# A change to a kernel

A Trainium2 kernel in raw Bass. Each change is traced through the code before it is run; then its result is given, and at the end why.

## The inputs

From the reference program:

~~~python
D_MODEL = 1024
BATCH = 1
SEQ = 512
DEPTH = 2
N_A_LAYERS = DEPTH // 2
N_B_LAYERS = DEPTH - N_A_LAYERS
MLSTM_HEADS = 8
MLSTM_QK_DIM = D_MODEL // 2 // MLSTM_HEADS
MLSTM_V_DIM = D_MODEL // MLSTM_HEADS
MLSTM_CHUNK = 64
MLSTM_SPLITS = [MLSTM_HEADS * MLSTM_QK_DIM, MLSTM_HEADS * MLSTM_QK_DIM, MLSTM_HEADS * MLSTM_V_DIM,
                MLSTM_HEADS * MLSTM_V_DIM, MLSTM_HEADS, MLSTM_HEADS]
MLSTM_IN = sum(MLSTM_SPLITS)
FOX_HEADS = 16
FOX_HEAD_DIM = D_MODEL // FOX_HEADS
FOX_BLOCK = 128
D_FF = 2816
CONV_WIDTH = 3
EPS = 1e-6
GRID_W = 64
CTX_LEN = 256
CHUNK = 128
A_GROUPS = 4
A_W = D_MODEL // 2
A_GROUP_DIM = A_W // A_GROUPS
B_HEAD_DIM = 64
B_W = D_MODEL // 2
B_HEADS = B_W // B_HEAD_DIM
WIN_H = 8
WIN_W = 16
MIX_IN = 2 * A_W + 3 * B_W
MIX_OUT = A_W + B_W
CONV_K = 31
CONV_W = D_MODEL
FFN = 4 * D_MODEL
N_EVEN = (DEPTH + 1) // 2
N_ODD = DEPTH // 2
NEG = -1e30
_drawn_inputs = setup_inputs
def setup_inputs(seed=0):
    out = dict(first_inputs(seed))
    for name, value in second_inputs(seed + 1).items():
        if name != "x":
            out[name + "_2"] = value
    return out
def setup_inputs(seed=0):
    import zlib
    import numpy as np
    out = dict(_drawn_inputs(seed))
    spreads = {}
    factors = {'ctx_2': 7.063,
     'c_ctx_2': 3.069,
     'norm_g_2': 3.366,
     'ln_v_g_2': 8.0,
     'b_sp_2': 7.914,
     'rpb_2': 64.0,
     'b_pw1_2': 35.934,
     'b_dw_2': 26.412,
     'ln_c_g_2': 41.724,
     'ln_c_b_2': 64.0,
     'b_pw2_2': 64.0}
    for name, (base, spread) in spreads.items():
        noise = np.random.default_rng([zlib.crc32(name.encode()), seed]).standard_normal(out[name].shape)
        drawn = base * np.exp(spread * noise) if base else spread * noise
        out[name] = __import__('jax').numpy.asarray(drawn.astype(out[name].dtype))
    for name, factor in factors.items():
        out[name] = (out[name] * factor).astype(out[name].dtype)
    return out
~~~

## The kernel

This version passes the check below. Parts that the changes do not touch are left out, as marked.

~~~python
from contextlib import ExitStack
import concourse.bass as bass
from concourse import mybir
ALU = mybir.AluOpType
ACT = mybir.ActivationFunctionType
AX = mybir.AxisListType
F32 = mybir.dt.float32
F32R = mybir.dt.float32r
P = 128
T = 512
TB = T // P
D = 1024
DT = D // P
CTX = 256
EPS = 1e-6
LN_EXP = "natural_log_exp_and_others"
EXP_TANH = "exp_and_others"
NEG = -1e30
FF1 = 2816
FF1_T = FF1 // P
FF2 = 4096
SLOTS = 4
KC = 4
# ... lines 24 to 32 stand in the diff
    ("norm_mix_pre", 16), ("norm_mix_post", 16), ("norm_ffn_pre", 16), ("norm_ffn_post", 16),
    ("mlstm_norm", 8), ("kv_norm", 8), ("ffn_conv_w", 264), ("ffn_conv_b", 88), ("norm_g_2", 32),
    ("ln_v_g_2", 4), ("b_pw1_2", 16), ("w_dw_2", 248), ("b_dw_2", 8), ("ln_c_g_2", 8), ("ln_c_b_2", 8),
    ("b_pw2_2", 8), ("final_g_2", 8), ("b_mod_2", 96), ("c_2", 8), ("c_ctx_2", 8), ("b_sp_2", 4),
]
ROW = {}
_n = 0
for _name, _rows in VECTORS:
    ROW[_name] = _n
    _n += _rows
VROWS = _n
VBLOCKS = -(-VROWS // P)
def vector_dmas():
    found = []
    for name, count in VECTORS:
        n = 0
        while n < count:
            r = ROW[name] + n
            m = min(count - n, P - r % P)
            found.append((name, n, r, m))
            n += m
    return found
FIRST_VECTORS = [found for found in vector_dmas() if found[2] < P]
OTHER_VECTORS = [found for found in vector_dmas() if found[2] >= P]
MIX_STAGES = ["m_q0", "m_k0", "m_v0", "m_o0", "m_v1", "m_o1", "m_q1", "m_k1", "m_v2", "m_o2", "m_v3", "m_o3"]
FOX_STAGES = ["x_q0", "x_g0", "x_q1", "x_g1", "x_q2", "x_g2", "x_q3", "x_g3"]
FOX_HEADS = 16
MIX_FIRST, MIX_WOVEN = MIX_STAGES[:6], MIX_STAGES[6:]
WOVEN_UNITS = [4, 4, 4, 4, 3, 3, 2, 0]
def linear_plan():
    stages = [(name, 1, 8) for name in MIX_STAGES] + [("m_out", 4, 8)]
    def ffn1(layer):
        for part, n in enumerate((8, 8, 6)):
            stages.append((f"f{layer}_up{part}", n, 8))
            stages.append((f"f{layer}_down{part}", 4, n))
    def ffn2(layer):
        for part in range(4):
# ... lines 70 to 77 left out
    stages.extend([("p_1", 8, 8), ("p_2", 4, 8)])
# ... lines 79 to 95 left out
def build(nc, a, out, consts):
    plan, chunks = linear_plan()
    with ExitStack() as ctx:
        arena = ctx.enter_context(nc.sbuf_tensor("arena", [P, 212736 // 4], F32))
        origin = 16512
        def at(name, offset, shape, dt=F32):
            return nc.alloc_sbuf_tensor_at(name, shape, dt, offset=origin + offset)
        def sem(name):
            return ctx.enter_context(nc.semaphore(name))
        K = 1024
        HP = 64
        X = at("X", 0, [P, DT, T])
        Y = at("Y", 16 * K, [P, DT, T])
        H_hi = at("H_hi", 32 * K, [P, DT, T], F32R)
        H_lo = at("H_lo", 48 * K, [P, DT, T], F32R)
# ... lines 111 to 113 left out
        hid_hi = at("hid_hi", 112 * K, [P, DT, T], F32R)
        hid_lo = at("hid_lo", 128 * K, [P, DT, T], F32R)
# ... lines 116 to 118 left out
        VT = at("VT", 184 * K + 512, [P, VBLOCKS * P])
# ... lines 120 to 160 left out
        x_tm = at("x_tm", 16 * K, [P, TB, D])
        v_rows = at("v_rows", 112 * K, [P, VBLOCKS, P])
        gate_w = [[at(f"gw{i}_{part}", base + 2 * K * j, [P, DT, width], F32R if j else F32)
# ... lines 164 to 168 left out
        mrows = at("mrows", 128 * K, [P, 7, T])
        o_tm = at("o_tm", 16 * K, [P, TB, D])
        mL = at("mL", 188 * K, [P, 2, 1280])
        mN = at("mN", 198 * K, [P, T])
        xK = at("xK", 112 * K, [P, DT, T])
        xV = at("xV", 128 * K, [P, TB, D])
        xQ = at("xQ", 144 * K, [P, DT, T])
        rows = at("rows", 144 * K, [P, 8, T])
        xL = at("xL", 160 * K, [P, 2, 10 * P])
        x_row = at("x_row", 172 * K, [16, 2, T], F32R)
        xN0 = at("xN0", 176 * K + 128, [P, 4, T])
        xN1 = [at("xN1_0", 170 * K, [P, T]), at("xN1_1", 200 * K, [P, T])]
        xPT = at("xPT", 188 * K, [P, 24 * P])
        ctx_tm = at("ctx_tm", 144 * K, [P, 2, D])
        ct = at("ct", 152 * K, [P, DT, CTX])
        ct_sq = at("ct_sq", 160 * K, [P, 2, CTX])
        g_tm = at("g_tm", 24 * K, [P, TB, 512])
        nK = at("nK", 112 * K, [P, 4, T])
        nV = at("nV", 120 * K, [P, TB, 512])
        cK = at("cK", 128 * K, [P, 4, CTX])
        cV = at("cV", 132 * K, [P, 2, 512])
        nQ = at("nQ", 136 * K, [P, 4, T])
        tbias = at("tbias", 144 * K, [P, 8, 10, 64])
        nPT = [at("nPT0", 164 * K, [P, 4, T]), at("nPT1", 176 * K + 128, [P, 4, T])]
        nVF = at("nVF", 176 * K + 128, [P, 4, T])
        nZ = at("nZ", 172 * K, [P, CTX])
        nB = at("nB", 173 * K, [P, T])
        bn_parts = at("bn_parts", 175 * K, [P, 16, 6])
        nL = [[at(f"nL{e}_{b}", where, [P, T]) for b, where in enumerate(places)]
              for e, places in enumerate(((188 * K, 190 * K, 192 * K, 194 * K), (196 * K, 198 * K, 200 * K, 173 * K)))]
        sel = at("sel", 112 * K, [P, 2, 16 * HP])
        rp = at("rp", 136 * K, [120, P])
        rm = at("rm", 137 * K, [P, 2, 8, 8])
        yp = at("yp", 112 * K, [P, 2, T + 2 * PAD])
# ... lines 203 to 208 stand in the diff
        raw_landed = [sem(f"raw_landed{i}") for i in range(SLOTS)]
        hi_done = sem("hi_done")
        lo_done = sem("lo_done")
        chunk_used = sem("chunk_used")
        pair_read = [sem(f"pair_read{p}") for p in range(2)]
        h_ready = sem("h_ready")
        h_hi = sem("h_hi")
        h_lo = sem("h_lo")
        n_sq = sem("n_sq")
        n_ss = sem("n_ss")
        n_sd = sem("n_sd")
        bank_done = sem("bank_done")
        bank_sum = sem("bank_sum")
        n_row = sem("n_row")
        r_t = sem("r_t")
        x_ready = sem("x_ready")
        x_dma = [sem(f"x_dma{i}") for i in range(2)]
        i_dma = sem("i_dma")
        v0_dma = sem("v0_dma")
        v_dma = sem("v_dma")
        x_turned = sem("x_turned")
        log_t = sem("log_t")
        log_c = sem("log_c")
        c_dma = sem("c_dma")
        cs_ready = sem("cs_ready")
        mod_landed = [sem(f"mod_landed{i}") for i in range(2)]
        mod_used = sem("mod_used")
        mod_s = sem("mod_s")
        mod_ok = sem("mod_ok")
        chain_d = sem("chain_d")
        sel_dma = [sem(f"sel_dma{i}") for i in range(2)]
        setup_p = sem("setup_p")
        setup_t = sem("setup_t")
        setup_c = sem("setup_c")
        g_dma = sem("g_dma")
        g_zero = sem("g_zero")
        g_hi = sem("g_hi")
        g_lo = sem("g_lo")
        g_mm = sem("g_mm")
        f_a = sem("f_a")
        f_d = sem("f_d")
        f_g = sem("f_g")
        f_m = sem("f_m")
        f_u = sem("f_u")
        hid_h = sem("hid_h")
        hid_l = sem("hid_l")
        root_t = sem("root_t")
        root_c = sem("root_c")
        row_a = sem("row_a")
        row_d = sem("row_d")
        row_t = sem("row_t")
        row_c = sem("row_c")
        ml = {k: sem(f"ml_{k}") for k in ("bc", "n1", "e", "s", "p", "num", "den", "ss", "z", "f", "y", "t")}
# ... lines 262 to 270 stand in the diff
        block = ctx.enter_context(nc.Block())
        vt = lambda name, t: VT[:, ROW[name] + t:ROW[name] + t + 1]
        def group_of(name, g):
            return plan[name]["group"] + g
        def wait_read(eng, name, g):
            n = group_of(name, g)
            eng.wait_ge(pair_read[n % 2], n // 2 + 1)
        def wait_all_read(eng, name):
            last = plan[name]["groups"] - 1
            wait_read(eng, name, last - 1)
            wait_read(eng, name, last)
        first_use = lambda name, g: group_of(name, g) // 2
        used_after = lambda name: 4 + 2 * group_of(name, plan[name]["groups"])
        ident4 = ident[:].unsqueeze(1).to_broadcast([P, TB, P])
        def h_ready_wait(eng, name, t):
            eng.wait_ge(h_ready, READY[name] + t + 1)
        def fill_act(act, name, ready, shift, after, n=T, after_upper=None, tiles=range(DT)):
            if after:
                act.wait_ge(chunk_used, after)
            for t in tiles:
                if t == KC and after_upper:
                    act.wait_ge(chunk_used, after_upper)
                h_ready_wait(act, name, t)
                if shift:
                    ins = act.activation(H_hi[:, t, 0:n], S[:, t % 4, 0:n], ACT.Identity, bias=shift(t))
                else:
                    ins = act.activation(H_hi[:, t, 0:n], S[:, t % 4, 0:n], ACT.Copy)
                ins.then_inc(h_hi, 1)
        def fill_dve(dve, name, produce, shift, after, n=T, after_upper=None):
            def low(t):
                if t == KC and after_upper:
                    dve.wait_ge(chunk_used, after_upper)
                dve.wait_ge(h_hi, FILL[name] + t + 1)
                if shift:
                    ins = dve.scalar_tensor_tensor(H_lo[:, t, 0:n], S[:, t % 4, 0:n], shift(t), H_hi[:, t, 0:n],
                                                   ALU.add, ALU.subtract)
                else:
                    ins = dve.tensor_tensor(H_lo[:, t, 0:n], S[:, t % 4, 0:n], H_hi[:, t, 0:n], ALU.subtract)
# ... lines 309 to 311 left out
            for t in range(DT):
# ... lines 313 to 336 left out
        def squared_banks(act, stage, name, p, g):
            for m in range(2):
# ... lines 339 to 342 left out
                one = act.activation(Y[:, 2 * g + m:2 * g + m + 1, :], G[:, 2 * p + m:2 * p + m + 1, :], ACT.Copy)
            one.then_inc(pair_read[p], 1)
# ... lines 345 to 354 left out
        def norm_act(act, name, src, ready, blocks=TB):
            i, n = NORM[name], blocks * P
            for t in range(DT if src is not None else 0):
# ... lines 358 to 365 left out
        def unscaled_act(act, name, source, weight, after):
            first = 8 * NORM[name]
            for t in range(DT):
# ... lines 369 to 386 left out
        def pre_dve(dve, name, src, gain, shift, after, blocks=TB):
            row = norm_dve(dve, name, blocks)
            n = blocks * P
            fill_dve(dve, name, lambda t, dst: dve.scalar_tensor_tensor(dst, src[:, t, 0:n], gain(t), row, ALU.mult,
                                                                        ALU.mult), shift, after, n)
        def residual_dve(dve, name, gain, between=None):
# ... lines 393 to 397 left out
            for t in range(DT):
# ... lines 399 to 485 left out
        def ffn1_dve(dve, link, layer, spare=None):
            base = HIDDEN[f"f{layer}"]
            cw = ROW["ffn_conv_w"] + 132 * layer
            for part in range(3):
                def up(i, p, g):
                    u = g + (base + 8 * part)
                    def tap(h, j):
                        w = VT[:, ds(g + (8 * part + 22 * h + cw + 44 * j), 1)]
                        k = 2 - j
                        return dve.scalar_tensor_tensor(S[:, h, k:T], SQ[:, h, 0:T - k], w, S[:, h, k:T],
                                                        ALU.mult, ALU.add)
# ... lines 497 to 503 left out
                    tap(0, 1).then_inc(f_d, 1)
                    dve.wait_ge(f_d, u * 4 + 1)
                    tap(0, 0).then_inc(f_d, 1)
                    dve.wait_ge(f_a, u * 2 + 2)
                    tap(1, 1).then_inc(f_d, 1)
                    dve.wait_ge(f_d, u * 4 + 3)
                    tap(1, 0).then_inc(f_d, 1)
# ... lines 511 to 548 left out
        def modulation_steps(dve, link, layer):
            first = 48 * layer
            for n in range(first, first + 48):
                _, block, quarter = MOD_UNITS[n]
                sums = [(0, mod_acc)] + ([(8, ctx_acc)] if layer == 0 and block < 4 else [])
                cols = slice(block * 512, block * 512 + 512)
# ... lines 555 to 557 left out
                for i, (vec, acc) in enumerate(sums):
                    if i:
                        yield
                    for kk in range(2):
                        k = 2 * quarter + kk
                        w, c = mod_w[:, n % 2, kk, :], cs[:, vec + k:vec + k + 1]
                        if k == 0:
                            one = dve.tensor_scalar(acc[:, cols], w, c, None, ALU.mult)
                        else:
                            one = dve.scalar_tensor_tensor(acc[:, cols], w, c, acc[:, cols], ALU.mult, ALU.add)
                        if kk == 0 or i < len(sums) - 1:
                            link(one)
                    if i == len(sums) - 1:
                        one.then_inc(mod_used, 1)
# ... lines 572 to 627 left out
        def mlstm_pe(pe, linear, linear_units, gate_rows, from_h, squares_behind):
# ... lines 629 to 637 left out
            def row(h):
                if h:
                    pe.wait_ge(ml["p"], 4 * h - 1)
                pe.matmul(M[:, 0, :], ident[0:8, h:h + 1].to_broadcast([8, P]), root[0:8, :], start=True,
                          stop=True).then_inc(ml["bc"], 1)
            def score(h, s, bank, col):
                hs = slice(HP * (h % 2), HP * (h % 2) + HP)
# ... lines 645 to 724 left out
        def mlstm_act(act):
            def evacuations(name):
# ... lines 727 to 734 left out
                elif name[2] == "v":
                    def out(i, p, _):
# ... lines 737 to 739 left out
                        for b in range(TB):
                            one = act.activation(mV[:, b, 2 * g:2 * g + 2, 0:P],
                                                 tokens_out(p)[:, b].rearrange("p (h n) -> p h n", h=2), ACT.Copy,
                                                 scale=token_root[:, b:b + 1])
                        one.then_inc(pair_read[p], 1)
                else:
                    def out(i, p, _):
                        for b in range(TB):
                            one = act.activation(o_tm[:, b, g * GC:g * GC + GC], tokens_out(p)[:, b], ACT.Sigmoid,
                                                 scale=token_root[:, b:b + 1])
                        one.then_inc(pair_read[p], 1)
# ... lines 751 to 769 left out
            def decays(h):
# ... lines 771 to 774 left out
                for s in range(TB):
                    part, bias = m_part(h, s), gates_T[:, 0, s, h:h + 1]
                    one = act.activation(part[:, 0:P], mN[:, s * P:s * P + P], ACT.Exp, bias=bias)
                    if s < 3:
                        one = act.activation(part[:, P:T - s * P], M[:, 0, (s + 1) * P:T], ACT.Exp, bias=bias,
                                             scale=-1.0)
                    one.then_inc(ml["e"], 1)
            def squares(h):
                act.wait_ge(ml["num"], h + 1)
                act.wait_ge(ml["den"], h + 1)
                for b in range(TB):
                    one = act.activation(m_part(h, 0)[:, b * P:b * P + P],
                                         M[:, 2 + b // 2, (b % 2) * (P + 1):(b % 2) * (P + 1) + P], ACT.Square,
                                         accum_out=stat[:, h, b:b + 1])
                one.then_inc(ml["ss"], 1)
# ... lines 790 to 828 left out
        def mlstm_dve(dve, link, spare):
# ... lines 830 to 859 left out
            dve.scalar_tensor_tensor(gates_T[:, 0], log_T[:].unsqueeze(2).to_broadcast([P, TB, 8]), -0.5,
# ... lines 861 to 865 left out
            def masked(h):
# ... lines 867 to 869 left out
                dve.tensor_tensor(mN[:].rearrange("p (b n) -> p b n", b=4),
                                  mask_st[:].unsqueeze(1).to_broadcast([P, TB, P]),
# ... lines 872 to 891 left out
            def output(h):
                dve.wait_ge(ml["f"], 2 * h + 2)
                wait_read(dve, f"m_o{h // 2}", 0)
                for b in range(TB):
                    y = o_tm[:, b, h * P:h * P + P]
                    one = dve.scalar_tensor_tensor(y, M[:, 2 + b // 2, (b % 2) * (P + 1):(b % 2) * (P + 1) + P],
                                                   n3[:, h, b:b + 1], y, ALU.mult, ALU.mult)
                one.then_inc(ml["y"], 1)
# ... lines 900 to 922 left out
        FOX_AHEAD = 4
# ... lines 924 to 929 left out
        def evacuated_by(step, each):
            done = units_by(step) if step >= 0 else FOX_AHEAD
            return sum((done >= 8 * m + 4) + (each - 1) * (done >= 8 * m + 8) for m in range(7))
# ... lines 933 to 940 left out
        def fox_pe(pe, linear, linear_units, from_h, squares_behind):
            def scores(n):
# ... lines 943 to 947 left out
                for e in range(2):
                    hs = slice(HP * e, HP * e + HP)
# ... lines 950 to 972 left out
            def row(h):
# ... lines 974 to 979 left out
                chosen = sel_x[:, h:h + 1].to_broadcast([16, P])
# ... lines 981 to 1026 left out
        def fox_act(act):
# ... lines 1028 to 1062 left out
            for t in range(KC, DT):
# ... lines 1064 to 1116 left out
        def fox_dve(dve, link):
# ... lines 1118 to 1125 left out
            def keys_out(i, p, g):
                dve.tensor_tensor(two(xK, g), G[:, 2 * p:2 * p + 2, :], root.unsqueeze(1).to_broadcast([P, 2, T]),
# ... lines 1128 to 1159 left out
            for t in range(KC, DT):
# ... lines 1161 to 1183 left out
            def masked(h):
                dve.wait_ge(fx["n0"], h + 1)
                link(dve.tensor_tensor(xN1[h % 2][:].rearrange("p (b n) -> p b n", b=4),
                                       xN0[:, h % 4, :].rearrange("p (b n) -> p b n", b=4),
                                       mask_ts[:].unsqueeze(1).to_broadcast([P, TB, P]), ALU.add))
# ... lines 1189 to 1209 left out
                        scaled(n - 1, e)
                if b == 2 and q:
                    output(q - 1)
                if b == 3 and q < FOX_PAIRS - 1:
                    masked(2 * q + 2)
                    masked(2 * q + 3)
                for _ in range(evacuated_by(n - 2, 2) - taken):
                    next(work)
                    taken += 1
                if n == WOVEN_STEPS + 1:
                    finish(work)
                for t in {27: (0, 1), 28: (2, 3), 29: (4,), 30: (5,)}.get(n, ()):
                    mixed(t)
            for e in range(2):
                scaled(FOX_STEPS - 1, e)
            mixed(6)
            output(FOX_PAIRS - 1)
            mixed(7)
        def second_loads(sp, load_stage, cols, pairs):
            w_in = a["w_in_2"][0]
            load_stage("c_k", cols(w_in, 1536))
            load_stage("c_v", cols(w_in, 2048))
            load_stage("n_u", cols(w_in, 0))
            load_stage("n_g", cols(w_in, 512))
            load_stage("n_v", cols(w_in, 2048))
            for g in range(2):
                for k, first in (("q", 1024), ("k", 1536)):
                    load_stage(f"n_{k}{g}", cols(w_in, first + GC * g))
            load_stage("n_out", cols(a["w_out_2"][0], 0))
            def ffn2(layer):
                for part in range(4):
                    load_stage(f"s{layer}_up{part}", cols(a["w_ff1_2"][layer], D * part))
                    load_stage(f"s{layer}_down{part}", cols(a["w_ff2_2"][layer][D * part:D * part + D, :], 0))
            ffn2(0)
# ... lines 1244 to 1253 stand in the diff
        def bias_pe(pe):
            pe.wait_ge(tb_r, 8)
            wait_all_read(pe, "c_v")
            for u in range(10):
                if u % 2 == 0:
                    pe.wait_ge(sel_dma[u // 2 % 2], 16 * (u // 4 + 1))
                if u >= 4:
                    pe.wait_ge(tb_e, u - 3)
                for c in range(8):
                    for a in range(2):
                        mm = pe.matmul(G[HP * a:HP * a + HP, u % 4, HP * c:HP * c + HP],
                                       sel[:, u // 2 % 2, HP * (8 * (u % 2) + c):HP * (8 * (u % 2) + c) + HP],
                                       rm[:, a, :, :].rearrange("p h r -> p (h r)"), start=(c == 0), stop=(c == 7),
                                       skip_group_check=True)
                mm.then_inc(tb_b, 1)
        def bias_rows_act(act):
            act.wait_ge(tb_t, 1)
            t = M[:, 2, 0:120].rearrange("p (h r) -> p h r", r=15)
            for r in range(8):
                rs = slice(32 * (r % 4), 32 * (r % 4) + 32)
                act.activation(rm[rs, r // 4], t[rs, :, 7 - r:15 - r], ACT.Copy).then_inc(tb_r, 1)
        def bias_act(act, u):
            act.wait_ge(tb_b, u + 1)
            act.activation(tbias[:, :, u, :].rearrange("p h (r c) -> p h r c", r=8),
                           G[:, u % 4, :].rearrange("p (c h r) -> p h r c", c=8, h=8), ACT.Copy).then_inc(tb_e, 1)
        def gating_turns(pe):
            pe.wait_ge(wsp_dma, 16)
            for g in range(4):
                mm = pe.transpose(M[:, 2, g * P:g * P + P], S[:, 0, g * P:g * P + P], ident[:])
            mm.then_inc(sg_t, 1)
            pe.wait_ge(sg_dg, 1)
            pe.matmul(M[:, 1, :], ones[:], Dg[:].rearrange("p b n -> p (b n)"), start=True,
                      stop=True).then_inc(sg_bc, 1)
        def gating_sums(pe):
            pe.wait_ge(sg_n, 1)
            pe.wait_ge(nv_c, 2)
            for g in range(4):
# ... lines 1291 to 1293 left out
                mm.then_inc(sg_m, 1)
        def gating_stats(dve, link):
            dve.tensor_tensor(Dg[:], ident4, VT[:, ROW["b_sp_2"]:ROW["b_sp_2"] + 4].unsqueeze(2).to_broadcast(
# ... lines 1297 to 1299 left out
            for j in range(16):
                one = dve.bn_stats(bn_parts[:, j, :], g_tm[:, j // 4, (j % 4) * P:(j % 4) * P + P])
            link(one)
            for j in range(16):
                one = dve.bn_aggr(bn[:, j, :], bn_parts[:, j, :])
            one.then_inc(sg_v, 1)
        def gating_centred(dve, link):
            dve.wait_ge(sg_r, 2)
            for j in range(16):
                v = g_tm[:, j // 4, (j % 4) * P:(j % 4) * P + P]
                one = dve.tensor_scalar(v, v, bn[:, j, 0:1], bn[:, j, 1:2], ALU.subtract, ALU.mult)
            one.then_inc(sg_n, 1)
        def gating_products(dve, link):
            dve.wait_ge(sg_b, 1)
            for g in range(4):
                dve.wait_ge(sg_m, g + 1)
                link(dve.scalar_tensor_tensor(S[:, 2 + g % 2, :].rearrange("p (b n) -> p b n", b=4),
                                              M[:, g, :].rearrange("p (b n) -> p b n", b=4), vt("ln_v_g_2", g),
                                              nB[:, g * P:g * P + P].unsqueeze(1).to_broadcast([P, 4, P]),
                                              ALU.mult, ALU.add))
                dve.tensor_tensor(Y[:, g, :], S[:, 2 + g % 2, :], Y[:, g, :], ALU.mult).then_inc(sg_y, 1)
        NEAR_AHEAD, NEAR_GROUPS = 2, 2
        NEAR_PAIRS = 4
        NEAR_STEPS = TB * NEAR_PAIRS
        NEAR_UNITS = (3, 3, 2, 2, 2, 2) + (0,) * (NEAR_STEPS - 6)
# ... lines 1325 to 1329 left out
        def near_by(step, each):
            done = NEAR_AHEAD + sum(NEAR_UNITS[:max(step + 1, 0)])
            return sum((done >= 8 * m + 4) + (each - 1) * (done >= 8 * m + 8) for m in range(NEAR_GROUPS))
        def near_pe(pe, linear, linear_units, from_h, squares_behind):
            even = from_h("even")
            def scores(n):
# ... lines 1336 to 1342 left out
                for e in range(2):
                    hs = slice(HP * e, HP * e + HP)
                    pe.matmul(M[:, e, NEAR_CTX[b]:NEAR_CTX[b] + CTX], nQ[hs, q, b * P:b * P + P], cK[hs, q, :], start=True,
                              stop=False, skip_group_check=True)
                for e in range(2):
                    hs = slice(HP * e, HP * e + HP)
                    mm = pe.matmul(M[:, e, slice(*NEAR_LOCAL[b])], nQ[hs, q, b * P:b * P + P], nK[hs, q, first:end],
# ... lines 1350 to 1431 left out
        def near_act(act):
            def evacuations(name):
                g = int(name[3])
                def out(i, p, _):
                    for m in range(2):
                        if name[2] == "q":
                            one = act.activation(nQ[:, 2 * g + m, :].rearrange("p (q r c) -> p q r c", q=4, r=8),
                                                 G[:, 2 * p + m, :].rearrange("p (r q c) -> p q r c", q=4, r=8),
                                                 ACT.Copy, scale=0.125)
                        else:
                            one = act.activation(nK[:, 2 * g + m, :].rearrange("p (u r c) -> p u r c", u=8, r=8),
                                                 G[:, 2 * p + m, :].rearrange("p (r u c) -> p u r c", u=8, r=8),
                                                 ACT.Copy)
                    one.then_inc(pair_read[p], 1)
                return group_steps(act, name, split_hi, out)
            def values_out(i, p, g):
                for m in range(2):
                    src = G[:, 2 * p + m, :].rearrange("p (r u c) -> p u r c", u=8, r=8)
                    dst = nVF[:, 2 * g + m, :].rearrange("p (u r c) -> p u r c", u=8, r=8)
                    act.activation(dst[:, 0:7], src[:, 1:8], ACT.Copy)
                    one = act.activation(dst[:, 7], src[:, 0], ACT.Copy)
                one.then_inc(pair_read[p], 1)
            def exps(n, e):
                b = n % TB
                part = nL[e][b][:, slice(*NEAR_ALL[b])]
# ... lines 1457 to 1480 left out
            act.wait_ge(sg_v, 1)
            act.activation(bn[:, :, 1:2], bn[:, :, 1:2], ACT.Ln, bias=eps[:, 0:1]).then_inc(sg_r, 1)
            act.wait_ge(sg_r, 1)
            act.activation(bn[:, :, 1:2], bn[:, :, 1:2], ACT.Exp, scale=-0.5).then_inc(sg_r, 1)
# ... lines 1485 to 1516 left out
        def near_dve(dve, link):
# ... lines 1518 to 1527 left out
            def logits(n, e):
                q, b = n // TB, n % TB
                ctx_cols, local = slice(NEAR_CTX[b], NEAR_CTX[b] + CTX), slice(*NEAR_LOCAL[b])
# ... lines 1531 to 1540 left out
            def scaled(n, e):
                b = n % TB
                part = nL[e][b][:, slice(*NEAR_ALL[b])]
# ... lines 1544 to 1578 left out
        def add_to_x(dve, link, name, mod, first, behind=None, spare=None, norm=None):
            def evacuate(i, p, g):
                if behind:
                    wait_read(dve, behind, g)
                for m in range(2):
# ... lines 1584 to 1586 left out
                    one = dve.scalar_tensor_tensor(x, G[:, 2 * p + m:2 * p + m + 1, :], mod[:, ds(g * 2 + (m + first), 1)],
                                                   x, ALU.mult, ALU.add)
                    if m == 0 and in_last(name, g):
                        one.then_inc(bank_sum, 1)
                one.then_inc(pair_read[p], 1)
# ... lines 1592 to 1625 left out
        def second_pe(pe, linear, linear_units, norm, from_h, squares_behind):
# ... lines 1627 to 1643 left out
            def taps(g, p):
                if g == 1:
                    pe.wait_ge(mod_ok, 4)
                pe.wait_ge(cv_w, 2 * g + 2)
                wait_read(pe, "p_1", g)
                pe.wait_ge(cv_x, 2 * g + 4)
                pe.wait_ge(cv_d, g + 1)
                low, high = slice(0, HP), slice(HP, P)
                for j in range(HALF_TAPS):
                    here, there = V_TAPS + j, V_TAPS + HALF_TAPS + j
                    for hs, bank in ((low, 2 * p), (high, 2 * p + 1)):
                        pe.matmul(M[hs, bank, :], tap_diag[hs, p, j, :], yp[hs, p, here:here + T], start=(j == 0),
# ... lines 1656 to 1660 left out
                mm.then_inc(cv_pe, 1)
            mod_columns(pe, 1, 36, 48)
            linear("p_1", H_hi, H_lo, need=from_h("odd"), behind=taps)
            wait_read(pe, "p_1", DT - 2)
            for t in range(DT):
                pe.wait_ge(cv_d, t + 3)
                mm = pe.matmul(G[:, 0, :], ones[:], Y[:, t, :], start=(t == 0), stop=(t == 7))
            mm.then_inc(cv_s, 1)
# ... lines 1669 to 1671 left out
            for t in range(DT):
                pe.wait_ge(fin_t, t + 1)
                if t >= 4:
                    pe.wait_ge(fin_c, t - 3)
                for b in range(TB):
                    mm = pe.transpose(G[:, t % 4, b * P:b * P + P], S[:, t % 4, b * P:b * P + P], ident[:])
                mm.then_inc(fin_m, 1)
        def second_act(act):
# ... lines 1680 to 1686 left out
            for t in range(DT):
# ... lines 1688 to 1700 left out
            def glu(i, p, g):
                act.wait_ge(pair_read[p], first_use("p_1", g))
                act.activation(S[:, p, :], G[:, 2 * p + 1, :], ACT.Sigmoid,
                               bias=VT[:, ds(g + (ROW["b_pw1_2"] + 8), 1)]).then_inc(glu_a, 1)
                wait_read(act, "p_1", g)
                act.wait_ge(cv_pe, g + 1)
                for to, hs in ((slice(HP, P), slice(0, HP)), (slice(0, HP), slice(HP, P))):
                    act.activation(yp_turned[to, p, PAD:PAD + T], yp[hs, p, PAD:PAD + T], ACT.Copy).then_inc(cv_x, 1)
            turned_taps = ROW["w_dw_2"] + 8 * (V_TAPS + HALF_TAPS)
            for to, hs in ((slice(HP, P), slice(0, HP)), (slice(0, HP), slice(HP, P))):
                act.activation(taps_turned[to, :], VT[hs, turned_taps:turned_taps + 8 * HALF_TAPS],
                               ACT.Copy).then_inc(cv_x, 1)
            groups(act, "p_1", split_hi, glu)
            act.preload_act_table_set(LN_EXP)
            norm_act(act, "conf", Y, lambda t: act.wait_ge(cv_m, t + 1))
            for t in range(DT):
                act.wait_ge(cv_t, t + 1)
                act.activation(Y[:, t, :], S[:, t % 4, :], ACT.Silu, bias=vt("ln_c_b_2", t)).then_inc(cv_y, 1)
# ... lines 1719 to 1729 left out
            for t in range(DT):
                act.wait_ge(fin_m, t + 1)
                act.activation(x_tm[:, :, t * P:t * P + P], G[:, t % 4, :].rearrange("p (b n) -> p b n", b=4),
                               ACT.Copy).then_inc(fin_c, 1)
        def split_one(act, t):
            act.wait_ge(cv_y, t + 1)
            act.activation(H_hi[:, t, :], Y[:, t, :], ACT.Copy).then_inc(h_hi, 1)
        tokens_out = lambda p: G[:, 2 * p:2 * p + 2, :].rearrange("p a (b n) -> p (a b) n", b=2)
        def plain(act, name, dst, src=None, func=ACT.Copy, scale=1.0, then=None):
            def evacuate(i, p, g):
                if in_last(name, g):
                    squared_banks(act, name, {"m_out": "post0", "x_out": "post1"}[name], p, g)
                    return
                s = src(p) if src else G[:, 2 * p:2 * p + 2, :]
                act.activation(dst(g), s, func, scale=scale).then_inc(pair_read[p], 1)
                if then:
                    then(i, p, g)
            groups(act, name, split_hi, evacuate)
        def second_dve(dve, link):
            pre_dve(dve, "even", X, lambda t: gain1[:, t:t + 1], lambda t: mods[0][:, t:t + 1], used_after("c_v"))
            for name in ("n_u", "n_g"):
                groups(dve, name, split_lo, None)
            near_dve(dve, link)
            add_to_x(dve, link, "n_out", mods[0], 16, norm="mlp0")
            pre_dve(dve, "mlp0", X, lambda t: gain2[:, t:t + 1], lambda t: mods[0][:, 24 + t:25 + t],
                    used_after("n_out"))
            held(dve, "n_out", split_lo)
            ffn2_dve(dve, link, 0)
            dve.wait_ge(chunk_used, used_after("s0_down3"))
            dve.memset(yp_turned[:], 0.0)
            link(dve.memset(yp[:], 0.0))
            dve.wait_ge(mod_ok, 3)
            pre_dve(dve, "odd", X, lambda t: gain1[:, t:t + 1], lambda t: mods[1][:, t:t + 1], used_after("s0_up3"))
            held(dve, "s0_down3", split_lo)
            mod_rest(dve, link, 1)
            def total_low(g, p):
                dve.wait_ge(cv_pe, g + 3)
# ... lines 1767 to 1775 stand in the diff
                dve.scalar_tensor_tensor(yp[:, p:p + 1, PAD:PAD + T], G[:, 2 * p:2 * p + 1, :],
                                         VT[:, ds(g + ROW["b_pw1_2"], 1)], S[:, p:p + 1, :], ALU.add,
                                         ALU.mult).then_inc(pair_read[p], 1)
                wait_read(dve, "p_1", g)
                y, other = Y[:, ds(g, 1), :], S[:, 2:3, :]
                tap = lambda j: VT[:, ds(g + (ROW["w_dw_2"] + 8 * j), 1)]
                link.post(dve.tensor_scalar(y, yp[:, p:p + 1, 0:T], tap(0), VT[:, ds(g + ROW["b_dw_2"], 1)],
                                            ALU.mult, ALU.add))
                link.post(dve.tensor_scalar(other, yp[:, p:p + 1, 1:1 + T], tap(1), None, ALU.mult))
                for j in range(2, V_TAPS):
                    acc = other if j % 2 else y
                    link.wait(1)
                    link.post(dve.scalar_tensor_tensor(acc, yp[:, p:p + 1, j:j + T], tap(j), acc, ALU.mult, ALU.add))
                link.wait(0)
                if g:
                    total_low(g - 1, 1 - p)
                dve.tensor_tensor(y, y, other, ALU.add).then_inc(cv_v, 1)
                if g:
                    total_high(g - 1, 1 - p)
                dve.wait_ge(cv_v, g + 1)
            groups(dve, "p_1", split_lo, glu)
            total_low(DT - 1, 1)
            total_high(DT - 1, 1)
            dve.wait_ge(cv_s, 1)
            for t in range(DT):
                dve.scalar_tensor_tensor(Y[:, t, :], G[:, 0, :], -1.0 / D, Y[:, t, :], ALU.mult,
                                         ALU.add).then_inc(cv_m, 1)
            dve.wait_ge(mod_ok, 4)
            for t in range(DT):
                one = dve.tensor_scalar(X[:, t, :], X[:, t, :], gb[:, t:t + 1], None, ALU.add)
            link(one)
            row = norm_dve(dve, "conf")
            def low(t):
                dve.wait_ge(h_hi, FILL["conf"] + t + 1)
                dve.tensor_tensor(H_lo[:, t, :], Y[:, t, :], H_hi[:, t, :], ALU.subtract).then_inc(h_lo, 1)
            for t in range(DT):
                if t >= 4:
                    dve.wait_ge(cv_y, t - 3)
                dve.scalar_tensor_tensor(S[:, t % 4, :], Y[:, t, :], vt("ln_c_g_2", t), row, ALU.mult,
                                         ALU.mult).then_inc(cv_t, 1)
# ... lines 1816 to 1824 left out
            for t in range(DT):
                if t >= 4:
                    dve.wait_ge(fin_m, t - 3)
                dve.scalar_tensor_tensor(S[:, t % 4, :], X[:, t, :], vt("final_g_2", t), row, ALU.mult,
                                         ALU.mult).then_inc(fin_t, 1)
# ... lines 1830 to 1837 left out
        def _(sp):
            x_rows = a["x"].rearrange("b (t p) d -> p (b t) d", p=P)
            for i in range(2):
                sp.dma_start(x_tm[:, :, i * 512:i * 512 + 512], x_rows[:, :, i * 512:i * 512 + 512]).then_inc(x_dma[i], 16)
            def load_chunk(src, j, n=KC):
                dst = raw[:, j, :].rearrange("p (k n) -> p k n", k=KC)[:, 0:n, :]
                if len(src.shape) == 4:
                    for h in range(2):
                        sp.dma_start(dst[:, :, h * P:h * P + P], src[:, :, h, :]).then_inc(raw_landed[j], 16)
                else:
                    sp.dma_start(dst, src).then_inc(raw_landed[j], 32)
            def load_stage(name, source):
                st = plan[name]
                for g in range(st["groups"]):
                    src = source(g)
                    for j in range(2):
                        chunk = 2 * group_of(name, g) + j
                        k1 = min(KC, st["ktiles"] - KC * j)
                        sp.wait_ge(lo_done, chunk + 1)
# ... lines 1857 to 1865 left out
            for name in MIX_STAGES:
                load_stage(name, cols(w_in, mix_column[name[2]] + GC * int(name[3])))
                if name == "m_q0":
                    sp.wait_ge(setup_p, 2)
                    for i in range(2):
                        sp.dma_start(gate_w[0][0][:, :, 32 * i:32 * i + 8],
                                     w_in.rearrange("(k p) n -> p k n", p=P)[:, :, 3072 + 8 * i:3080 + 8 * i],
                                     allow_slow_non_contiguous=True).then_inc(g_dma, 16)
                    vector_loads(sp, OTHER_VECTORS, v_dma)
                    sp.dma_start(mask_ts[:], consts["mask"]).then_inc(c_dma, 16)
                    sp.dma_start(mask_st[:], consts["mask_t"]).then_inc(c_dma, 16)
                    sp.dma_start(b_m[:], a["mlstm_b_gate"].rearrange("a (g h) -> (a h) g", g=2),
                                 allow_slow_non_contiguous=True).then_inc(c_dma, 16)
                    sp.dma_start(b_x[:], a["kv_b_f"].rearrange("(h a) -> h a", a=1),
                                 allow_slow_non_contiguous=True).then_inc(c_dma, 16)
            load_stage("m_out", cols(a["mlstm_w_out"].rearrange("a d n -> (a d) n"), 0))
            def ffn1(layer):
                for part, n in enumerate((8, 8, 6)):
                    load_stage(f"f{layer}_up{part}", pairs(a["ffn_w_up"][layer], 8 * P * part, FF1))
                    down = a["ffn_w_down"][layer][8 * P * part:8 * P * part + n * P, :]
                    load_stage(f"f{layer}_down{part}", cols(down, 0))
            ffn1(0)
            load_stage("kv_v", cols(a["kv_w"], 1024))
            load_stage("kv_k", cols(a["kv_w"], 0))
            for name in FOX_STAGES:
                load_stage(name, cols(a["fox_w_qg"][0], {"q": 0, "g": 1024}[name[2]] + GC * int(name[3])))
            load_stage("x_out", cols(a["fox_w_out"][0], 0))
            ffn1(1)
            second_loads(sp, load_stage, cols, pairs)
        @block.gpsimd
        def _(pool):
            pool.memset(v_rows[:], 0.0).then_inc(setup_p, 1)
            pool.memset(ones[:], 1.0).then_inc(chunk_used, 4)
            pool.memset(eps[:], EPS).then_inc(lo_done, 4)
            pool.memset(gate_w[0][0][:], 0.0).then_inc(setup_p, 1)
# ... lines 1901 to 1906 stand in the diff
            pool.wait_ge(cv_x, 2)
            each = half_ident[:].unsqueeze(1).to_broadcast([P, HALF_TAPS, HP])
            for t in range(DT):
                p = t % 2
                pool.wait_ge(cv_pe, t + 1)
                pool.tensor_tensor(tap_diag[:, p, 0:HALF_TAPS], each,
                                   taps[:, V_TAPS:V_TAPS + HALF_TAPS, t:t + 1].to_broadcast([P, HALF_TAPS, HP]),
                                   ALU.mult).then_inc(cv_w, 1)
# ... lines 1915 to 1920 stand in the diff
                st = plan[name]
                for g in range(st["groups"]):
                    gg = group_of(name, g)
                    p = gg % 2
                    if first_use(name, g):
                        pe.wait_ge(pair_read[p], first_use(name, g))
                    for j in range(2):
                        c = 2 * p + j
                        pe.wait_ge(lo_done, 2 * gg + j + 5)
                        nk = min(KC, st["ktiles"] - KC * j)
                        wh = w_hi[:, c, :].rearrange("p (k n) -> p k n", k=KC)
                        wl = w_lo[:, c, :].rearrange("p (k n) -> p k n", k=KC)
                        if mode == "F":
                            apart = j == 1 and in_last(name, g)
                            for step in range(2 * nk):
                                k, m = (step % nk, step // nk) if apart else (step // 2, step % 2)
                                t = KC * j + k
                                if g == 0 and m == 0:
                                    need(t)
                                ms = slice(m * P, m * P + P)
                                for q, (lw, rh) in enumerate(((wh, hi), (wh, lo), (wl, hi))):
                                    mm = pe.matmul(G[:, 2 * p + m, 0:n], lw[:, k, ms], rh[:, t, 0:n],
                                                   start=(t == 0 and q == 0),
                                                   stop=(t == st["ktiles"] - 1 and q == 2),
                                                   skip_group_check=True)
                                if apart and step == nk - 1:
                                    mm.then_inc(bank_done, 1)
                                if m == 1 and (k + 1) % every == 0 and k < nk - 1:
                                    yield
                        else:
                            for b in range(n // P):
                                bs = slice(b * P, b * P + P)
                                for k in range(nk):
                                    t = KC * j + k
# ... lines 1955 to 1989 left out
            def norm(name, blocks=TB, between=None):
                for t in range(DT):
# ... lines 1992 to 2008 left out
            def x_turn(t):
# ... lines 2010 to 2013 left out
                for b in range(TB):
                    mm = pe.transpose(x_bank(t)[:, b * P:b * P + P], x_tm[:, b, t * P:t * P + P], ident[:])
# ... lines 2016 to 2085 left out
            for t in range(DT):
# ... lines 2087 to 2091 left out
        def _(act):
# ... lines 2093 to 2100 left out
            for t in range(DT):
# ... lines 2102 to 2135 left out
            def kv_values_out(i, p, g):
                act.wait_ge(root_c, 1)
                for b in range(TB):
                    one = act.activation(xV[:, b, g * GC:g * GC + GC], tokens_out(p)[:, b], ACT.Copy,
                                         scale=root_T[:, b:b + 1])
                one.then_inc(pair_read[p], 1)
# ... lines 2142 to 2156 left out
        def _(dve):
            link = Chain(dve, chain_d)
# ... lines 2159 to 2179 left out
            for t in range(4, DT):
# ... lines 2181 to 2232 left out
class Chain:
    def __init__(self, engine, semaphore):
        self.engine, self.semaphore, self.n = engine, semaphore, 0
    def __call__(self, ins):
        ins.then_inc(self.semaphore, 1)
        self.n += 1
        self.engine.wait_ge(self.semaphore, self.n)
    def post(self, ins):
        ins.then_inc(self.semaphore, 1)
        self.n += 1
    def wait(self, behind):
        self.engine.wait_ge(self.semaphore, self.n - behind)
# ... lines 2245 to 2281 left out
~~~

## The check

Each version is built for the chip and then run in the instruction-level simulator with its race detector on. The run must end, and the outputs must be finite and agree with the reference within bounds. A version can fail by a data race, a semaphore race, a deadlock, NaN or inf, wrong values, a read of memory that it has not written, or a refusal by the build. The simulator fills memory that was never written with NaN and refuses most reads of bytes that still belong to an earlier tile.

## Change 1, to the kernel above

~~~diff
--- before.py
+++ after.py
@@ -24,9 +24,10 @@
 GC = 256
 CONV_K = 31
 PAD = CONV_K // 2
-PE_TAPS = 14
+PE_TAPS = 10
 HALF_TAPS = PE_TAPS // 2
-V_TAPS = CONV_K - PE_TAPS
+POOL_TAPS = 7
+V_TAPS = CONV_K - PE_TAPS - POOL_TAPS
 def ds(a, n):
     return bass.ds(a, n)
 VECTORS = [
@@ -203,6 +204,7 @@
         tap_diag = at("tap_diag", 117 * K, [P, 2, PE_TAPS, HP])
         yp_turned = at("yp_turned", 125 * K, [P, 2, T + 2 * PAD])
         taps_turned = at("taps_turned", 130 * K, [P, 8 * HALF_TAPS])
+        pool_sum = at("pool_sum", 132 * K, [P, 2, T])
         half_ident = at("half_ident", 131 * K, [P, HP])
         G = ctx.enter_context(nc.psum_tensor("G", [P, 4, 512], F32))
         M = ctx.enter_context(nc.psum_tensor("M", [P, 4, 512], F32))
@@ -262,9 +264,9 @@
         fx = {k: sem(f"fx_{k}") for k in ("bc", "n0", "s", "m", "e", "p", "t", "pt", "o", "y")}
         na = {k: sem(f"na_{k}") for k in ("s", "m", "e", "p", "t", "pt", "o", "y")}
         (rp_dma, tb_t, tb_r, tb_b, sg_y, nv_t, nv_c, tb_e, ctx_dma, ct_t, ct_c, wsp_dma, sg_t, sg_w, sg_dg, sg_bc, sg_b, sg_v,
-         sg_r, sg_n, sg_m, glu_a, cv_d, cv_s, cv_m, cv_t, cv_y, cv_w, cv_pe, cv_v, cv_a, cv_x, cv_h, fin_t, fin_m, fin_c) = [
+         sg_r, sg_n, sg_m, glu_a, cv_d, cv_s, cv_m, cv_t, cv_y, cv_w, cv_pe, cv_v, cv_a, cv_x, cv_h, cv_g, cv_l, fin_t, fin_m, fin_c) = [
             sem(k) for k in ("rp_dma tb_t tb_r tb_b sg_y nv_t nv_c tb_e ctx_dma ct_t ct_c wsp_dma sg_t sg_w sg_dg sg_bc sg_b "
-                             "sg_v sg_r sg_n sg_m glu_a cv_d cv_s cv_m cv_t cv_y cv_w cv_pe cv_v cv_a cv_x cv_h fin_t fin_m "
+                             "sg_v sg_r sg_n sg_m glu_a cv_d cv_s cv_m cv_t cv_y cv_w cv_pe cv_v cv_a cv_x cv_h cv_g cv_l fin_t fin_m "
                              "fin_c").split()]
         TOKENS = [(hid_l, 1), (cv_pe, 2), (cv_d, 2)]
         done = sem("done")
@@ -1244,10 +1246,12 @@
             load_stage("p_1", pairs(a["w_pw1_2"][0], 0, D))
             load_stage("p_2", cols(a["w_pw2_2"][0], 0))
             ffn2(1)
-            sp.wait_ge(fin_c, 8)
             out_v = out.rearrange("a (b p) d -> p (a b) d", p=P)
-            sp.dma_start(out_v, x_tm[:]).then_inc(done, 16)
-            sp.wait_ge(done, 16)
+            for t in range(1, DT, 2):
+                sp.wait_ge(fin_c, t + 1)
+                part = slice((t - 1) * P, (t + 1) * P)
+                sp.dma_start(out_v[:, :, part], x_tm[:, :, part]).then_inc(done, 16)
+            sp.wait_ge(done, 64)
         def bias_rows_pe(pe):
             pe.wait_ge(rp_dma, 64)
             pe.transpose(M[:, 2, 0:120], rp[:], ident[0:120, 0:120]).then_inc(tb_t, 1)
@@ -1767,9 +1771,12 @@
                 y = Y[:, g, :]
                 dve.tensor_tensor(y, y, M[:, 2 * p, :], ALU.add).then_inc(cv_a, 1)
             def total_high(g, p):
-                dve.wait_ge(cv_a, g + 1)
+                dve.wait_ge(cv_a, 2 * g + 1)
                 y = Y[:, g, :]
-                dve.tensor_tensor(y, y, M[:, 2 * p + 1, :], ALU.add).then_inc(cv_d, 1)
+                dve.tensor_tensor(y, y, M[:, 2 * p + 1, :], ALU.add).then_inc(cv_a, 1)
+                dve.wait_ge(cv_a, 2 * g + 2)
+                dve.wait_ge(cv_g, g + 1)
+                dve.tensor_tensor(y, y, pool_sum[:, p, :], ALU.add).then_inc(cv_d, 1)
             def glu(i, p, g):
                 dve.wait_ge(glu_a, g + 1)
                 dve.wait_ge(cv_pe, g + 1)
@@ -1901,6 +1908,7 @@
             pool_mod(pool)
             pool.wait_ge(chunk_used, used_after("s0_down3"))
             taps = VT[:, ROW["w_dw_2"]:ROW["w_dw_2"] + 8 * CONV_K].rearrange("p (j t) -> p j t", t=8)
+            link = Chain(pool, cv_l)
             turned = taps_turned[:].rearrange("p (j t) -> p j t", t=8)
             pool.tensor_tensor(half_ident[:], ident[:, 0:HP], ident[:, HP:P], ALU.add).then_inc(cv_h, 1)
             pool.wait_ge(cv_h, 1)
@@ -1915,6 +1923,17 @@
                 pool.tensor_tensor(tap_diag[:, p, HALF_TAPS:PE_TAPS], each,
                                    turned[:, :, t:t + 1].to_broadcast([P, HALF_TAPS, HP]),
                                    ALU.mult).then_inc(cv_w, 1)
+                wait_read(pool, "p_1", t)
+                pool.wait_ge(cv_d, t + 1)
+                first = CONV_K - POOL_TAPS
+                link(pool.tensor_scalar(pool_sum[:, p, :], yp[:, p, first:first + T], taps[:, first, t:t + 1], None,
+                                        ALU.mult))
+                for j in range(first + 1, CONV_K):
+                    one = pool.scalar_tensor_tensor(pool_sum[:, p, :], yp[:, p, j:j + T], taps[:, j, t:t + 1],
+                                                    pool_sum[:, p, :], ALU.mult, ALU.add)
+                    if j < CONV_K - 1:
+                        link(one)
+                one.then_inc(cv_g, 1)
         @block.tensor
         def _(pe):
             def linear_units(name, hi, lo, mode="F", need=None, n=T, behind=None, every=2):
~~~

### Trace

1. The hunks, in order.
 - Constants: `PE_TAPS` 14→10, so `HALF_TAPS` 7→5. `POOL_TAPS = 7` is new, and `V_TAPS` goes 17→14.
 - Buffer `pool_sum`, `[P, 2, T]` fp32 at 132 K. `tap_diag` and `taps_turned` shrink with the constants.
 - Semaphores `cv_g` and `cv_l` are added to both name lists.
 - Output: one DMA of `x_tm` becomes four, gated by `fin_c`; `done` is awaited at 64.
 - `total_high`: `cv_a` now gets two increments per group, and a third add takes `pool_sum[:, p, :]`.
 - Pool: a `Chain(pool, cv_l)`.
 - Pool loop: seven multiply-accumulate taps per `t`, ending in `cv_g`.

2. Tap coverage. DVE runs taps 0 and 1, then `range(2, V_TAPS)`, so 0–13. PE uses `here = V_TAPS + j` = 14–18 and `there = V_TAPS + HALF_TAPS + j` = 19–23. Pool has `first = CONV_K - POOL_TAPS` = 24 and runs 24–30. The total is 14+10+7 = 31, each tap once.
 `turned_taps` is `ROW + 8*19` with 40 columns, and `taps_turned` has 8·5 = 40. Its view with t=8 gives 5 rows, the width of `HALF_TAPS:PE_TAPS`. The tap columns in `taps` are 8j+t, the same as DVE's `g + (ROW + 8*j)`. Coverage is exact.

3. Bytes. `yp` is 2·542·4 = 4336 bytes from 112 K. `tap_diag` is 2·10·64·4 = 5120 bytes, 117–122 K. `yp_turned` runs from 125 K to about 129.2 K, `taps_turned` is 160 bytes at 130 K, and `half_ident` is 256 bytes at 131 K. `pool_sum` is 4096 bytes, 132–136 K. None of these overlap.
 Could `pool_sum` hit a live tenant? 132–136 K lies in `hid_lo` (128–144 K) and in earlier-phase tiles such as `cV`, `xV`, `mrows`. `hid_lo` feeds the down products up to `s0_down3`. Pool passes `pool.wait_ge(chunk_used, used_after("s0_down3"))` before the first write, so that use has finished. The left-out allocations at lines 120 to 160 cannot be checked. Anything permanent there would already be overwritten by `hid_lo`.

4. `pool_sum` reuse. Trip t writes slot t%2 after `pool.wait_ge(cv_d, t + 1)`. `TOKENS` names `(cv_d, 2)`, and PE's final wait `cv_d, t + 3` for group t agrees with two starting tokens. At t=0 the wait is 1 and at t=1 it is 2, both met by the tokens. At t=2 the wait is 3, met by the last add of `total_high(0)`, which reads slot 0. At t=7 the wait is 8, which is `total_high(5)`, the last reader of slot 1. The slot is free each time.

5. Pool's reads of `yp`. `wait_read(pool, "p_1", t)` waits for the `pair_read[p]` increment. In this stage that increment rides on the `scalar_tensor_tensor` writing `yp[:, p:p+1, PAD:PAD+T]`. The pads come from `link(dve.memset(yp[:], 0.0))`, complete before that DVE write. The widest slice is `30:542`, exactly the 542 columns. Nothing unwritten is read.
 The group index is a Python number, since `wait_read` uses `n % 2` as a list index. Pool's p = t%2 is already paired with PE's bank parity through `tap_diag`.

6. Can DVE overwrite `yp[:, p]` while Pool still reads it? In `glu(g)` the printed waits before the write are `glu_a, g + 1` and `cv_pe, g + 1`; the second covers only PE's taps of g-2. For g=2, `glu(1)` earlier on the same queue ran `total_high(0, 0)`, which contains `dve.wait_ge(cv_g, 1)`. Pool gives that increment on its last op for t=0. At g=5, `glu(4)` ran `total_high(3)`, waiting for `cv_g` 4, and group 3 shares slot 1 with group 5. At g=7, `total_high(5)` waited for 6. The write therefore follows the reads by a semaphore.

7. Pool against itself. The Trainium skill's GPSIMD page warns that consecutive Pool instructions are not a barrier between Q7 cores. Here tap 24 goes through `link`, and taps 25–29 too, each with an increment and a wait at the new count: 6 per trip, 48 in all on `cv_l`. Tap 30 increments `cv_g` alone. The next trip writes the other slot, and the return to this slot is ordered by step 4. No unordered accumulate remains.

8. `cv_a` counts. g=0: `total_low` makes 1, `total_high` waits 2·0+1 = 1, its first add makes 2, and it waits 2. g=3: starts at 6, makes 7, waits 7, makes 8, waits 8. g=7 ends at 16. Only these two functions increment it in the printed code. The third add reads `y` after the wait for `2*g + 2`, so the same-engine read-after-write is fenced.
 `cv_d` now fires after the third add. PE's overwrite of the M banks in `taps(g)` waits for `cv_d, g + 1`, and the bank reads of g-2 finished before that increment. The closing `ones` matmul waits for `t + 3` and sees the full `Y`.

9. A deadlock through Pool's new stall? Pool trip t builds both halves of `tap_diag` first, giving `cv_w` 2t+2, and then waits for DVE's `yp` write of group t. DVE `glu(t)` reaches that write before its own `total_low(t-1)`. `taps(t)` on PE needs `cv_w` 2t+2, which needs Pool's trip t-1 finished.
 Trial at t=1: Pool trip 0 needs `glu(0)`'s write and the tokens. Pool trip 1 then builds `tap_diag`. DVE `glu(1)` writes `yp`, waits in `total_low(0)` for `cv_pe` 3 from `taps(0)`, whose `cv_w` 2 came in trip 0, then in `total_high(0)` for `cv_g` 1, also from trip 0.
 Trial at t=4: trip 4 needs `cv_pe` 5 from `taps(2)`, then `glu(4)`'s write, then `cv_d` 5 from `total_high(2)` inside `glu(3)`. All of these precede `glu(5)`, which is what needs `cv_g` 5. At the end `total_high(7, 1)` needs trip 7, whose `cv_d` 8 comes from `total_high(5)`. No wait points forward.

10. Operand legality. Pool's operands are all fp32 in SBUF from partition 0: `yp`, `pool_sum`, and `[P, 1]` columns of `VT`. None is in PSUM. The rearranged `taps[:, j, t:t+1]` is one element per partition. Does Pool take `tensor_scalar` and `scalar_tensor_tensor` with a pointer scalar? The Trainium skill does not say for these two. It describes Pool as a programmable engine and names `tensor_tensor`. This stays a residual build risk. On DVE, the third add has both SBUF inputs starting at partition 0.

11. Output DMAs. t = 1, 3, 5, 7 give columns 0–256, 256–512, 512–768 and 768–1024. ACT writes `x_tm` columns t·128 with each `fin_c`, so a wait for t+1 covers both tiles; later ACT writes touch disjoint columns. Each DMA adds 16 to `done`, and the sole wait is for the sum 64. The DMA page's warning about two DMAs sharing a semaphore concerns intermediate thresholds; the full sum is reached only when all four have landed.

12. Remaining counts. The unpacking lists carry `cv_g cv_l` in the same position in both. The printed semaphore total, near 130, is below the 256 on the core, of which some are reserved. After the loop, later `hid_lo` writes follow DVE's reads of `pool_sum`: Pool's writes reach DVE by `cv_g`, and the conformer output depends on every `total_high`.

13. Weighing. The riskiest new access is Pool's read of `yp`, which no direct wait in `glu` protects; `dve.wait_ge(cv_g, g + 1)` in the preceding trip's `total_high` closes it. Sums, counts and ranges agree. What is left is whether the builder takes the two op forms on Pool. The forecast is a pass.

Verdict before the run: it passes the check (chance of passing: 80 in 100).

### Result

The version was refused by the build.

~~~text
ValueError: I-1316: Engine Pool is invalid for TensorScalarPtr instruction. Must be DVE. A scalar_tensor_tensor runs only on the Vector engine (DVE), and the compiler refuses the program. Use nc.vector.scalar_tensor_tensor
  line 2298, in kernel: build(nc, views, out, consts)
  line 1902, in build: @block.gpsimd
  line 1932, in _: one = pool.scalar_tensor_tensor(pool_sum[:, p, :], yp[:, p, j:j + T], taps[:, j, t:t + 1],
~~~

## Trying a fix

Step 10 left both Pool forms open as a build risk; the message settles one. It refuses line 1932, `one = pool.scalar_tensor_tensor(pool_sum[:, p, :], ...)`, the form change 1 added for taps 25 to 30, because Pool may not issue it. The `pool.tensor_scalar` for tap 24 stands earlier and drew no refusal, and no other printed Pool line has the refused form. A repair that keeps seven taps on Pool takes a product and a separate add, so the product needs its own 2048 bytes. The change cut `tap_diag` from 7168 to 5120 bytes, which frees exactly 122 K to 124 K, bytes that Pool already wrote in this phase of the passing version. Each add must wait for its product, and each next product for the add that read the buffer, across trips too, where the closing add raises only `cv_g`.

~~~diff
--- before.py
+++ after.py
@@ -206,4 +206,5 @@
         taps_turned = at("taps_turned", 130 * K, [P, 8 * HALF_TAPS])
         pool_sum = at("pool_sum", 132 * K, [P, 2, T])
+        pool_term = at("pool_term", 122 * K, [P, T])
         half_ident = at("half_ident", 131 * K, [P, HP])
         G = ctx.enter_context(nc.psum_tensor("G", [P, 4, 512], F32))
@@ -1930,9 +1931,10 @@
                                         ALU.mult))
                 for j in range(first + 1, CONV_K):
-                    one = pool.scalar_tensor_tensor(pool_sum[:, p, :], yp[:, p, j:j + T], taps[:, j, t:t + 1],
-                                                    pool_sum[:, p, :], ALU.mult, ALU.add)
+                    link(pool.tensor_scalar(pool_term[:], yp[:, p, j:j + T], taps[:, j, t:t + 1], None, ALU.mult))
+                    one = pool.tensor_tensor(pool_sum[:, p, :], pool_sum[:, p, :], pool_term[:], ALU.add)
                     if j < CONV_K - 1:
                         link(one)
                 one.then_inc(cv_g, 1)
+                pool.wait_ge(cv_g, t + 1)
         @block.tensor
         def _(pe):
~~~

The refused form is gone; Pool's adds are `tensor_tensor`, which it already issues. `link` now runs 12 times a trip, 96 in all, and `cv_g` still rises once per trip, so the new wait for `t + 1` needs only Pool's own add. `pool_term` ends at 124 K, below `yp_turned` at 125 K. The main risks are a later refusal of `tensor_scalar` with a pointer scalar on Pool, and a race or count fault that the build refusal hid. A pass is likely. Chance of passing: 82 in 100.

The patched version passed the check.

The run confirms that the refused form was the fault and that the patched version builds, `tensor_scalar` on Pool included, and passes; it was not run on a chip. The patch cures the fault and keeps all seven Pool taps. With one `pool_term`, each product waits for the add before it; the taps of change 1 were chained one behind the other as well. No run tested the closing `pool.wait_ge(cv_g, t + 1)` alone, so its need is not proven.

## Why change 1 failed

The rule comes from the message: a `scalar_tensor_tensor` runs only on the Vector engine, whatever its operands and waits. The build takes a product by `tensor_scalar` and a separate `tensor_tensor` add on Pool. Before the change the printed kernel kept every `scalar_tensor_tensor` on `dve`, and its printed Pool arithmetic was `tensor_tensor`, so nothing met the rule.

On a chip. The build refuses this version, so no program exists and nothing reaches a chip.

The trace in hindsight. Step 10 went wrong in how it weighed its own question. It asked whether Pool takes `tensor_scalar` and `scalar_tensor_tensor` with a pointer scalar, left both as "a residual build risk", and step 13 forecast a pass. Pool's being a programmable engine does not show that it takes a fused form that no printed Pool line used. The patched version shows that the two forms differ: the first builds on Pool and the second does not.

The hint in the printed code was that `tap_diag` and `half_ident` are made on Pool with `tensor_tensor`, while every printed `scalar_tensor_tensor` is on `dve`.

Step 8 says that the bank reads of g-2 end before the `cv_d` that `taps(g)` awaits. That holds: `cv_d, g + 1` with two tokens needs g-1 increments, through group g-2. Apart from the chain on `cv_l`, which grows from 48 to 96, the change's waits and counts stand unaltered in the patched version, which ran and passed.

Step 5 calls `30:542` the widest slice and equates it with the 542 columns. Every tap's slice is 512 columns wide; this one only reaches furthest, to the last column of `yp`. The step's conclusion about unwritten bytes does not depend on that wording.

To carry over. When a change moves arithmetic to Pool, check each op form as well as its operands: a `scalar_tensor_tensor` is refused there, while a `tensor_scalar` product followed by a `tensor_tensor` add built and passed in this kernel.
